# A change to a kernel

A Trainium2 kernel in raw Bass. Each change is traced through the code before it is run; then its result is given, and at the end why.

## The inputs

From the reference program:

~~~python
D_MODEL = 1024
BATCH = 1
SEQ = 1024
DEPTH = 2
DEC_BATCH = 1
DEC_SEQ = 64
PAST_LEN = 512
CHUNK = 64
QBLK = 128
N_A = DEPTH // 2
N_B = DEPTH - N_A
H_A = 8
DK_A = 64
DV_A = 2 * DK_A
QA = H_A * 2 * DK_A
H_B = 16
KV_B = 4
G_B = H_B // KV_B
DH_B = 64
D_FF = 2816
CONV_W = 3
PLE_DIM = 256
N_BUCKETS = 32
MAX_DIST = 128
EPS = 1e-6
NEG = -1e30
kernel_name = "yoco_diffattn_fox_stream_step"
_drawn_inputs = setup_inputs
def setup_inputs(seed: int = 0) -> dict:
    key = jax.random.key(seed)
    ks = jax.random.split(key, 32)
    def nrm(k, shape, scale):
        return jax.random.normal(k, shape, jnp.float32) * scale
    D = D_MODEL
    return {
        'x_prompt': nrm(ks[0], (BATCH, SEQ, D), 1.0),
        'x_sample': nrm(ks[1], (DEC_BATCH, DEC_SEQ, D), 1.0),
        'p_prompt': nrm(ks[2], (DEPTH, BATCH, SEQ, PLE_DIM), 1.0),
        'p_sample': nrm(ks[3], (DEPTH, DEC_BATCH, DEC_SEQ, PLE_DIM), 1.0),
        'cache_a_k': nrm(ks[4], (N_A, DEC_BATCH, H_A, PAST_LEN, 2 * DK_A), 1.0),
        'cache_a_v': nrm(ks[5], (N_A, DEC_BATCH, H_A, PAST_LEN, DV_A), 1.0),
        'cache_b_k': nrm(ks[6], (DEC_BATCH, KV_B, PAST_LEN, DH_B), 1.0),
        'cache_b_v': nrm(ks[7], (DEC_BATCH, KV_B, PAST_LEN, DH_B), 1.0),
        'cache_b_logf': jax.nn.log_sigmoid(nrm(ks[8], (DEC_BATCH, H_B, PAST_LEN), 1.0) + 2.0),
        'state_ffn_conv': nrm(ks[9], (DEPTH, DEC_BATCH, CONV_W - 1, 2 * D_FF), 1.0),
        'attn_norm': 1.0 + nrm(ks[10], (DEPTH, D), 0.01),
        'w_qkv_a': nrm(ks[11], (N_A, D, 3 * QA), D ** -0.5),
        'lambda_qk': nrm(ks[12], (N_A, 4, DK_A), 0.1),
        'subln_a': 1.0 + nrm(ks[13], (N_A, DV_A), 0.01),
        'w_o_a': nrm(ks[14], (N_A, H_A * DV_A, D), (H_A * DV_A) ** -0.5),
        'rel_bias': nrm(ks[15], (N_BUCKETS, H_A), 0.5),
        'kv_norm': 1.0 + nrm(ks[16], (D,), 0.01),
        'w_kvf_b': nrm(ks[17], (D, 2 * KV_B * DH_B + H_B), D ** -0.5),
        'b_f': 2.0 + nrm(ks[18], (H_B,), 0.1),
        'w_q_b': nrm(ks[19], (N_B, D, H_B * DH_B), D ** -0.5),
        'w_o_b': nrm(ks[20], (N_B, H_B * DH_B, D), (H_B * DH_B) ** -0.5),
        'ffn_norm': 1.0 + nrm(ks[21], (DEPTH, D), 0.01),
        'w_ffn_in': nrm(ks[22], (DEPTH, D, 2 * D_FF), D ** -0.5),
        'ffn_conv_w': nrm(ks[23], (DEPTH, CONV_W, 2 * D_FF), CONV_W ** -0.5),
        'ffn_conv_b': nrm(ks[24], (DEPTH, 2 * D_FF), 0.01),
        'w_ffn_out': nrm(ks[25], (DEPTH, D_FF, D), D_FF ** -0.5),
        'ple_norm': 1.0 + nrm(ks[26], (DEPTH, D), 0.01),
        'w_ple_gate': nrm(ks[27], (DEPTH, D, D), D ** -0.5),
        'w_ple_proj': nrm(ks[28], (DEPTH, PLE_DIM, D), PLE_DIM ** -0.5),
        'final_norm': 1.0 + nrm(ks[29], (D,), 0.01),
    }
def setup_inputs(seed=0):
    import zlib
    import numpy as np
    out = dict(_drawn_inputs(seed))
    spreads = {}
    factors = {'cache_b_logf': 28.199,
     'attn_norm': 4.536,
     'subln_a': 7.956,
     'kv_norm': 23.065,
     'ffn_norm': 5.054,
     'ffn_conv_b': 7.19,
     'ple_norm': 64.0,
     'final_norm': 34.438,
     'cache_a_k': 8.0,
     'cache_a_v': 8.0,
     'cache_b_k': 3.498,
     'cache_b_v': 5.118,
     'b_f': 3.295}
    for name, (base, spread) in spreads.items():
        noise = np.random.default_rng([zlib.crc32(name.encode()), seed]).standard_normal(out[name].shape)
        drawn = base * np.exp(spread * noise) if base else spread * noise
        out[name] = __import__('jax').numpy.asarray(drawn.astype(out[name].dtype))
    for name, factor in factors.items():
        out[name] = (out[name] * factor).astype(out[name].dtype)
    return out
~~~

## The kernel

This version passes the check below. Parts that the changes do not touch are left out, as marked.

~~~python
from contextlib import ExitStack
import numpy as np
import concourse.bass as bass
from concourse import mybir
F32 = mybir.dt.float32
F32R = mybir.dt.float32r
ALU = mybir.AluOpType
ACT = mybir.ActivationFunctionType
AX = mybir.AxisListType
P = 128
D = 1024
KT = D // P
# ... lines 13 to 18 left out
HA, DVA = 8, 128
# ... lines 20 to 24 left out
SEGS = [(0, 384), (384, 384), (768, 320)]
# ... lines 26 to 65 left out
TILES_A = 72
AT_STEP = (("K", 1), ("Q", 1), ("V", 1), ("K", 2), ("Q", 2), ("V", 2), ("Q", 0), ("K", 0), ("V", 0))
TOKENS = {0: ("V", 0), 1: ("K", 1), 3: ("V", 1), 4: ("K", 2), 5: ("C", 0), 6: ("V", 2), 8: ("K", 0)}
def job_at(n):
    h, t = divmod(n, 9)
    kind, s = AT_STEP[t]
    head = h + (t >= 6)
    return (kind, head, s) if head < HA else None
def job_number(kind, h, s):
    if h == 0 and s == 0:
        return "KQV".index(kind)
    n = AT_STEP.index((kind, s))
    return 3 + 9 * (h - (n >= 6)) + n
# ... lines 79 to 99 left out
TURNED_A = turn_order_a()
# ... lines 101 to 124 left out
def program(nc, x_prompt, x_sample, p_prompt, p_sample, cache_a_k, cache_a_v, cache_b_k, cache_b_v,
# ... lines 126 to 131 left out
    with ctx:
        base = (nc.sbuf_base + 63) // 64 * 64
        names = [0]
        def place(word, shape, dt=F32):
            names[0] += 1
            return nc.alloc_sbuf_tensor_at(f"t{names[0]}", shape, dt, offset=base + 4 * word).ap()
        X0, H0, W0 = 0, KT * T, 3 * KT * T
        x = place(X0, [P, KT, T])
        h_hi = place(H0, [P, KT, T], F32R)
        h_lo = place(H0 + KT * T, [P, KT, T], F32R)
# ... lines 142 to 148 left out
        gains = place(C0 + 384, [P, 64])
# ... lines 150 to 177 left out
        rel_rows = place(S0 + 2832, [P, 8, RELW])
        xtok = [place(S0 + 9216 + 1024 * s, [P, D]) for s in range(4)]
        N0 = S0 + 14944
        sq = [place(N0 + T * s, [P, T]) for s in range(2)]
        acc = place(N0 + 2 * T, [P, T])
        hn = [place(N0 + 384 * s, [P, 384]) for s in range(5)]
        rstd = place(N0 + 3 * T, [P, T])
        q_hi = place(S0, [P, T], F32R)
        q_lo = place(S0 + T, [P, T], F32R)
        k_hi = place(S0 + 2 * T, [P, T], F32R)
        k_lo = place(S0 + 3 * T, [P, T], F32R)
        kc_hi = place(S0 + 4 * T, [P, PAST], F32R)
# ... lines 190 to 203 left out
        p_a = [place(S0 + 10112, [P, 2, 1024]), place(N0, [P, 2, 1024])]
        o_raw = place(N0 + 2048, [P, T])
        o_rest = place(N0 + 2048, [P, T], F32R)
        oa_high = [place(N0 + 2048 + T + 384 * s, [P, 384], F32R) for s in range(2)]
        osq = place(N0 + 3904, [P, P])
# ... lines 209 to 242 left out
        kk_lo = place(N0, [P, NK], F32R)
        ck_raw = place(N0 + 1600, [P, 4, P])
        lcat = place(N0 + 2 * T, [16, PAST + TS])
        yb = place(H0, [P, KT, T])
        ytok = [place(S0 + 1024 * s, [P, D]) for s in range(4)]
        assert 4 * max(N0 + 4 * T, S0 + 17152 + 2 * T) + base <= nc.sbuf_usable_end, (
            4 * (N0 + 4 * T) + base, nc.sbuf_usable_end)
        ps = ctx.enter_context(nc.psum_tensor("ps", [P, 8, 512], F32))
        psf = ps[:, :, :].rearrange("p a b -> p (a b)")
        rel_dram = nc.dram_tensor("rel_rows_dram", [P, 8, RELW], F32, kind="Internal")
        oah_dram = nc.dram_tensor("out_a_high_dram", [P, KT, T], F32, kind="Internal").ap()
        oal_dram = nc.dram_tensor("out_a_low_dram", [P, KT, T], F32, kind="Internal").ap()
# ... lines 255 to 258 left out
        oh_dram = nc.dram_tensor("out_high_dram", [P, KT, T], F32, kind="Internal").ap()
        ol_dram = nc.dram_tensor("out_low_dram", [P, KT, T], F32, kind="Internal").ap()
        def sem(name):
            return ctx.enter_context(nc.semaphore(name))
# ... lines 263 to 271 left out
        sq_done, acc_done, mean_done, rstd_done = sem("sq_done"), sem("acc_done"), sem("mean_done"), sem("rstd_done")
        hn_done, hh_done, hl_done = sem("hn_done"), sem("hh_done"), sem("hl_done")
        q_high, qkv_kept = sem("q_high"), sem("qkv_kept")
        k_high, k_low = sem("k_high"), sem("k_low")
        qkv_loaded, qkv_round, qkv_split, job_done = sem("qkv_loaded"), sem("qkv_round"), sem("qkv_split"), sem("job_done")
        k_rawed, v_rawed, ktok_kept, v_kept = sem("k_rawed"), sem("v_rawed"), sem("ktok_kept"), sem("v_kept")
# ... lines 278 to 285 stand in the diff
        pv_done, o_done, osq_done, orstd_done, on_done = sem("pv_done"), sem("o_done"), sem("osq_done"), sem("orstd_done"), sem("on_done")
        ot_kept = sem("ot_kept")
        add_done = sem("add_done")
# ... lines 289 to 304 left out
        ln_done, oln_done = sem("ln_done"), sem("oln_done")
        c_high, c_low = sem("c_high"), sem("c_low")
        y_turned, y_kept_v, y_kept_a = sem("y_turned"), sem("y_kept_v"), sem("y_kept_a")
# ... lines 308 to 313 stand in the diff
        def stored_a(s, heads):
            return (32 if s == 2 else 16) * heads
        def scored(n, m):
# ... lines 317 to 321 left out
        def _(sp):
            for src, r in ((attn_norm, G_ATTN), (ffn_norm, G_FFN), (ple_norm, G_PLE)):
# ... lines 324 to 344 left out
            def qkv_chunk(kind, h):
                j = 3 * h + kind
                if j:
                    sp.wait_ge(qkv_split, j)
# ... lines 349 to 374 left out
            def store_output_a(h, s):
                a, w = SEGS[s]
                j = 3 * h + s
# ... lines 378 to 386 stand in the diff
            load_cached_keys(0)
            load_cached_values(0)
            sp.wait_ge(rel_stored, 16)
            load_bias(0)
            qkv_chunk(0, 1)
            for h in range(HA):
                store_keys_a(h, 0)
# ... lines 394 to 399 stand in the diff
                if h < HA - 1:
                    load_bias(h + 1)
                store_values_a(h, 1)
# ... lines 403 to 405 left out
                if h < HA - 1:
                    qkv_chunk(1, h + 1)
                    load_cached_keys(h + 1)
                    qkv_chunk(2, h + 1)
                else:
# ... lines 411 to 426 stand in the diff
                c0 = at[f"F{l}"][0]
                def up(c, i, j):
                    for kt in range(2):
# ... lines 430 to 462 left out
            sp.wait_ge(hl_done, 24 * 4)
# ... lines 464 to 492 left out
            def load_output(U):
                sp.dma_start(h_hi[:, U, :].bitcast(F32), oh_dram[:, U, :]).then_inc(o_loaded, 16)
                sp.dma_start(h_lo[:, U, :].bitcast(F32), ol_dram[:, U, :]).then_inc(o_loaded, 16)
# ... lines 496 to 541 left out
        def _(pool):
# ... lines 543 to 549 left out
            def split(c, i=0, per=0, ffn=None):
                slot = c % 2
                if ffn is None:
                    pool.wait_ge(w_loaded[slot], reg(i, 8 * per, 16 * (c // 2 + 1)))
                    if c >= 2:
                        pool.wait_ge(chunk_done, reg(i, per, c - 1))
                    round_up(c, i, per)
                else:
                    pool.wait_ge(w_high_act, reg(i, per, (f_chunks - 1) * ffn + c - (f0, f1)[ffn]))
                take_rest(c)
# ... lines 560 to 564 left out
            def take_rest(c):
                slot = c % 2
                pool.tensor_tensor(w_lo[slot][:, :], w_raw[slot][:, :], w_hi[slot][:, :].bitcast(F32),
                                   ALU.subtract).then_inc(w_split, 1)
            def weigh(c, gain):
# ... lines 570 to 573 left out
                pool.tensor_tensor(rows, rows, gains[:, gain:gain + KT].unsqueeze(2).broadcast_to([P, KT, P]),
                                   ALU.mult).then_inc(w_gained, 1)
# ... lines 576 to 583 left out
            def split_qkv(kind, h):
                j = 3 * h + kind
                pool.wait_ge(qkv_loaded, 16 * (j + 1))
                if h:
                    pool.wait_ge(job_done, job_number("KQV"[kind], h - 1, 2) + 1)
                pool.tensor_tensor(qkv_hi[kind], qkv_raw, zero.broadcast_to([P, CHUNK]), ALU.add).then_inc(qkv_round, 1)
                pool.wait_ge(qkv_round, j + 1)
                pool.tensor_tensor(qkv_lo[kind], qkv_raw, qkv_hi[kind].bitcast(F32), ALU.subtract).then_inc(qkv_split, 1)
            def keys_rest(h, s):
                a, w = SEGS[s]
                pool.wait_ge(k_high, 3 * h + s + 1)
                pool.wait_ge(k_rawed, 3 * h + s + 1)
                pool.tensor_tensor(k_lo[:, a:a + w], k_raw[:, 0:w], k_hi[:, a:a + w].bitcast(F32), ALU.subtract).then_inc(k_low, 1)
            def split_bias(h):
# ... lines 598 to 604 left out
                pool.tensor_tensor(bias_lo, bias_raw, bias_hi.bitcast(F32), ALU.subtract).then_inc(bias_split, 1)
            def split_output_a(h, s):
                a, w = SEGS[s]
                j = 3 * h + s
                pool.wait_ge(ot_kept, 9 * h + 3 * s + 3)
                if h < HA - 1:
                    if j >= 2:
                        pool.wait_ge(oa_stored[(j - 2) % 3], 32 * ((j - 2) // 3 + 1))
                    hi, lo = oa_high[j % 2][:, 0:w], o_rest[:, a:a + w]
                else:
                    pool.wait_ge(job_done, 72)
                    hi, lo = h_hi[:, 7, a:a + w], h_lo[:, 7, a:a + w]
                pool.tensor_tensor(hi, o_raw[:, a:a + w], zero.broadcast_to([P, w]), ALU.add).then_inc(oa_round, 1)
                pool.wait_ge(oa_round, j + 1)
                pool.tensor_tensor(lo, o_raw[:, a:a + w], hi.bitcast(F32), ALU.subtract).then_inc(oa_split, 1)
# ... lines 620 to 623 left out
            for n in range(TILES_A + 4):
# ... lines 625 to 629 left out
                job = job_at(n)
                if h < HA and job is not None and job[0] == "K":
                    keys_rest(job[1], job[2])
                if h < HA - 1 and 4 <= t <= 6:
# ... lines 634 to 643 stand in the diff
            splits(f0 + f_chunks, ck)
            for c in range(ck, cb + 2):
                weigh(c, G_KV if c < cb else G_ATTN + 8)
                round_up(c)
                take_rest(c)
            def split_values(i):
# ... lines 650 to 656 left out
                pool.tensor_tensor(v_both[:, :, 64:P], vb_raw, v_both[:, :, 0:64].bitcast(F32), ALU.subtract).then_inc(v_split, 1)
            def pair_queries(U, s):
                a, w = SEGS[s]
# ... lines 660 to 662 left out
            def split_output(U, s):
                a, w = SEGS[s]
# ... lines 665 to 670 left out
                else:
                    pool.wait_ge(chunk_done, cb + 8)
                    hi, lo = h_hi[:, 7, a:a + w], h_lo[:, 7, a:a + w]
                pool.tensor_tensor(hi, o_rawb[:, a:a + w], zero.broadcast_to([P, w]), ALU.add).then_inc(o_round, 1)
                pool.wait_ge(o_round, j + 1)
                pool.tensor_tensor(lo, o_rawb[:, a:a + w], hi.bitcast(F32), ALU.subtract).then_inc(o_split, 1)
            def scale(n):
                w, c = width_b(n), 2 * (n % 4)
                pool.wait_ge(rz_done, 72 + n + 1)
                for m, scaled in enumerate((scaled0, scaled1)):
                    probs = p_b[n % 3][m][:, 0:w]
                    pool.tensor_tensor(probs, probs, rz[:, c + m:c + m + 1].broadcast_to([P, w]), ALU.mult).then_inc(scaled, 1)
# ... lines 683 to 722 left out
        def _(pe):
# ... lines 724 to 727 left out
            def column_jobs(c, i, per, before=None, first_h=None, segments=(0, 1, 2)):
# ... lines 729 to 731 left out
                for s in segments:
# ... lines 733 to 735 left out
                    for k in range(KT):
                        if first_h is not None:
                            pe.wait_ge(hl_done, first_h + KT * s + k + 1)
# ... lines 739 to 798 left out
            def bank_kept(i):
                kind, index = TURNED_A[i]
                kept = {"P": t_high, "K": ktok_kept, "V": v_kept, "C": kc_low, "O": ot_kept}[kind]
                pe.wait_ge(kept, index + 1)
# ... lines 803 to 811 left out
            def tokens_a(kind, index):
                if kind == "C":
                    pe.wait_ge(kc_loaded, 16 * (index + 1))
# ... lines 815 to 818 left out
                pe.wait_ge(rawed, index + 1)
# ... lines 820 to 827 left out
            def scores_a(n):
# ... lines 829 to 853 left out
                for m in range(2):
                    for c0, c1, _, _, _ in pieces:
                        b0 = max(c0, first)
                        if b0 < c1:
                            for part in (bias_hi, bias_lo):
                                last = pe.matmul(psf[:, 1024 * m + b0:1024 * m + c1], ident_r[:, :], part[:, b0 + o:c1 + o],
                                                 start=False, stop=part is bias_lo, skip_group_check=True)
                    last.then_inc(s_done, 1)
            def values_a(n):
# ... lines 863 to 870 left out
                for g, blocks in enumerate(groups):
                    k = first_turn_a(n) + g
                    pe.wait_ge(t_high, k + 1)
                    for b, (_, vi, r) in enumerate(blocks):
                        v = vc[r:P, vi - 9] if vi >= 9 else v_a[r:P, vi]
                        mm = pe.matmul(ps[:, 6, 0:P], aT[r:P, k % 2, 128 * b:128 * b + 128], v, start=g == 0 and b == 0,
                                       stop=g == len(groups) - 1 and b == len(blocks) - 1, skip_group_check=True)
                    mm.then_inc(pv_done, 1)
            def qkv_job(job, first, end):
                kind, h, s = job
                j = job_number(kind, h, s)
                a, w = SEGS[s]
                c = "KQV".index(kind)
                hi, lo = qkv_hi[c], qkv_lo[c]
                if first == 0:
                    if s == 0:
                        pe.wait_ge(qkv_split, 3 * h + c + 1)
                    if h == 0:
                        pe.wait_ge(hl_done, KT * (s + 1))
                    if j > 3:
                        earlier, eh, es = job_at(j - 4)
                        pe.wait_ge({"K": k_rawed, "Q": qkv_kept, "V": v_rawed}[earlier], 3 * eh + es + 1)
                    else:
                        pe.wait_ge(rel_copied, 8)
                for k in range(first, end):
                    mm = three(ps[:, 7, 0:w], hi[:, 128 * k:128 * k + 128], lo[:, 128 * k:128 * k + 128],
                               h_hi[:, k, a:a + w], h_lo[:, k, a:a + w], k == 0, k == KT - 1)
# ... lines 898 to 912 stand in the diff
                    job = job_at(n) if n < TILES_A else None
                    if 0 <= u < TILES_A:
                        probabilities_a(u)
                    if n < TILES_A:
                        scores_a(n)
                    if job is not None:
                        qkv_job(job, 0, 4)
                    if 0 <= u < TILES_A:
                        values_a(u)
                    if token_at(n) is not None:
                        tokens_a(*token_at(n))
                    if n >= 3:
                        output_a(n - 3)
# ... lines 926 to 936 stand in the diff
                    column_jobs(j, 0, 0, sum_free)
            def scores_b(n, m):
                U, t = divmod(n, 9)
# ... lines 940 to 962 left out
            def values_b(k):
# ... lines 964 to 970 left out
                for b, (_, vi, r) in enumerate(groups[g]):
                    for part in (bT_hi, bT_lo):
                        mm = pe.matmul(ps[:, 6, 0:256], v_both[r:P, vi, :], part[r:P, k % 2, 256 * b:256 * b + 256],
                                       start=g == 0 and b == 0 and part is bT_hi,
                                       stop=g == len(groups) - 1 and b == len(groups[g]) - 1 and part is bT_lo,
                                       skip_group_check=True)
                mm.then_inc(pv_done, 1)
# ... lines 978 to 986 left out
            def queries_b(U, first, end):
                c = cb + U
                for e in range(first, end):
# ... lines 990 to 995 left out
                    mm = three(ps[:, 7, 0:w], w_hi[c % 2][:, 128 * k:128 * k + 128], w_lo[c % 2][:, 128 * k:128 * k + 128],
                               h_hi[:, k, a:a + w], h_lo[:, k, a:a + w], k == 0, k == KT - 1)
                    if k == KT - 1:
                        mm.then_inc(gemm_done if s < 2 else chunk_done, 1)
# ... lines 1000 to 1108 left out
            for b, (a0, _) in enumerate(BLOCKS):
                if b % 3 == 0:
                    pe.wait_ge(hn_done, 24 * 6 + KT * (b // 3 + 1))
# ... lines 1112 to 1119 left out
        def _(act):
# ... lines 1121 to 1134 left out
            def root(n, s):
                a, w = SEGS[s]
                if s == 0:
                    act.preload_act_table_set("natural_log_exp_and_others")
                act.wait_ge(mean_done, 3 * n + s + 1)
                act.activation(rstd[:, a:a + w], ps[:, s, 0:w], ACT.Ln, bias=eps_mean).then_inc(ln_done, 1)
                act.wait_ge(ln_done, 3 * n + s + 1)
                act.activation(rstd[:, a:a + w], rstd[:, a:a + w], ACT.Exp, scale=-0.5).then_inc(rstd_done, 1)
            def high_step(n, j):
                a, w = SEGS[j // KT]
                act.wait_ge(hn_done, 24 * n + j + 1)
                act.activation(h_hi[:, j % KT, a:a + w], hn[j % 5][:, 0:w], ACT.Copy).then_inc(hh_done, 1)
            def norm_high(n):
                for j in range(24):
                    if j in (0, 2, 5):
                        root(n, (0, 2, 5).index(j))
                    high_step(n, j)
# ... lines 1152 to 1168 left out
            act.activation(ident_r, ident, ACT.Copy).then_inc(setup_a, 1)
            act.activation(causal_r, causal_in, ACT.Copy).then_inc(setup_a, 1)
            act.wait_ge(x_kept, 18)
            for k in range(KT):
                square(0, k)
                act.wait_ge(rel_made, k + 1)
                act.activation(rel_rows[:, k, :], ps[:, 4 + k % 4, 0:RELW], ACT.Copy).then_inc(rel_copied, 1)
            act.wait_ge(rel_copied, 8)
            act.dma_start(rel_dram.ap(), rel_rows).then_inc(rel_stored, 16)
# ... lines 1178 to 1184 stand in the diff
                    i = SLOT_A["P", k]
                    w = 128 * len(blocks)
                    act.wait_ge(t_done, i + 1)
                    if k >= 2:
                        act.wait_ge(pv_done, k - 1)
                    act.activation(aT[:, k % 2, 0:w], ps[:, 4 + i % 2, 0:w], ACT.Copy).then_inc(t_high, 1)
# ... lines 1191 to 1205 left out
            def job_kept(kind, h, s):
                a, w = SEGS[s]
                j, i = job_number(kind, h, s), 3 * h + s
                src = ps[:, j if j < 3 else 7, 0:w]
                act.wait_ge(job_done, j + 1)
                if kind == "K":
                    act.activation(k_hi[:, a:a + w], src, ACT.Copy).then_inc(k_high, 1)
                    if i:
                        act.wait_ge(k_low, i)
                        act.wait_ge(t_done, SLOT_A["K", i - 1] + 1)
                    act.activation(k_raw[:, 0:w], src, ACT.Copy).then_inc(k_rawed, 1)
                elif kind == "Q":
                    act.activation(q_hi[:, a:a + w], src, ACT.Copy, scale=0.125).then_inc(q_high, 1)
                else:
                    if i:
                        act.wait_ge(t_done, SLOT_A["V", i - 1] + 1)
                    act.activation(v_raw[:, 0:w], src, ACT.Copy).then_inc(v_rawed, 1)
            def cached_keys_high(h):
                i = SLOT_A["C", h]
                act.wait_ge(t_done, i + 1)
                act.activation(kc_hi, ps[:, 4 + i % 2, 0:PAST], ACT.Copy).then_inc(kc_high, 1)
            def queries_high(U, s, bank):
                a, w = SEGS[s]
# ... lines 1229 to 1232 left out
                for m in range(2):
                    q = act.activation(q_both[0:64, m, a:a + w], ps[64 * m:64 * m + 64, bank, 0:w], ACT.Copy, scale=0.125)
                q.then_inc(q_high, 1)
            def high_b(k):
# ... lines 1237 to 1241 left out
                act.activation(bT_hi[:, k % 2, 0:w], ps[:, 4 + k % 2, 0:w], ACT.Copy).then_inc(t_high, 1)
# ... lines 1243 to 1247 left out
            def output_top(n):
# ... lines 1249 to 1251 left out
                    act.wait_ge(o_done, 72 + n - 1)
                act.activation(o_top[r:r + 64, :, :].rearrange("p m q -> p (m q)"), ps[0:64, 6, 0:256], ACT.Copy).then_inc(o_half, 1)
            act.wait_ge(rel_stored, 16)
# ... lines 1255 to 1273 stand in the diff
                def high(i, per, tile, buf, kt):
                    act.wait_ge(ff_made, reg(i, per, tile + 1))
                    act.activation(ff_hi[buf][:, kt, :], ffr[:, 0:T], ACT.Copy).then_inc(ff_high, 1)
                def weights_high(c, i):
# ... lines 1278 to 1280 left out
                    act.activation(w_hi[slot], w_raw[slot], ACT.Copy).then_inc(w_high_act, 1)
                def up(c, g, i, j, buf, first=False):
                    for q in range(4):
# ... lines 1284 to 1286 left out
                        for s in range(3):
# ... lines 1288 to 1290 left out
                            if s < 2:
                                a, n = SEGS[s]
                                act.activation(ub[:, 2 + a:2 + a + n], ps[:, s, 0:n], ACT.Copy).then_inc(u_kept, 1)
                            else:
# ... lines 1295 to 1302 left out
                                act.activation(ub[:, 2 + 768:2 + 1024], ps[:, 2, 0:256], ACT.Copy)
                                act.activation(ub[:, 1028:1028 + TS], ps[:, 2, 256:320], ACT.Copy).then_inc(u_kept, 1)
# ... lines 1305 to 1314 left out
            def ple(l, n):
# ... lines 1316 to 1323 left out
                for k in range(2):
                    for s, (a, w) in enumerate(SEGS):
                        act.wait_ge(p_turned, 6 * l + 3 * k + s + 1)
                        act.activation(act_hi[:, k, a:a + w], ps[:, 3 * k + s, 0:w], ACT.Copy).then_inc(p_high, 1)
# ... lines 1328 to 1330 left out
                for j in range(24):
# ... lines 1332 to 1337 left out
                    act.activation(pj[:, j // 3, a:a + w], ps[:, 4 + j % 4, 0:w], ACT.Copy).then_inc(pj_kept, 1)
# ... lines 1339 to 1350 left out
            for s in range(3):
                act.wait_ge(k_stored[s], stored_a(s, HA))
                act.wait_ge(v_stored[s], stored_a(s, HA))
# ... lines 1354 to 1372 left out
            def keys_high(p):
                act.wait_ge(kvf_kept, 3 * p + 6)
                act.wait_ge(kk_stored, 32 * p)
                act.activation(kk_hi[:, 0:TP], kvraw[p][:, 0:TP], ACT.Copy).then_inc(kk_high, 1)
                act.activation(kk_hi[:, TP + PAST:NK], kvraw[p][:, TP:T], ACT.Copy).then_inc(kk_high, 1)
                k = KV_TURNS[p] + 3
                act.wait_ge(t_done, len(TURNED_A) + k + 1)
                act.activation(kk_hi[:, TP:TP + PAST], ps[:, 4 + k % 2, 0:PAST], ACT.Copy).then_inc(kk_high, 1)
# ... lines 1381 to 1388 left out
            act.activation(c_first[:, 0:TP], fb[0][:, 0:TP], ACT.Copy, scale=-1.0).then_inc(c_high, 1)
            act.activation(c_first[:, TP:NK], fb[3][:, 0:PAST + TS], ACT.Copy, scale=-1.0).then_inc(c_high, 1)
# ... lines 1391 to 1424 left out
            for b in range(9):
# ... lines 1426 to 1428 left out
                act.activation(ytok[b % 4][:, 512:1024], ps[:, 4 + (2 * b + 1) % 4, :], ACT.Copy).then_inc(y_kept_a, 1)
# ... lines 1430 to 1437 left out
        def _(dve):
# ... lines 1439 to 1466 left out
            def normalise(n, last=False, segments=(0, 1, 2)):
                st, col = n, NORMS[n]
                def low(j):
                    k, (a, w) = j % KT, SEGS[j // KT]
                    dve.wait_ge(hh_done, 24 * n + j + 1)
                    dve.tensor_tensor(h_lo[:, k, a:a + w], hn[j % 5][:, 0:w], h_hi[:, k, a:a + w].bitcast(F32),
                                      ALU.subtract).then_inc(hl_done, 1)
                for j in range(KT * segments[0], KT * segments[-1] + KT):
                    k, (a, w) = j % KT, SEGS[j // KT]
                    if k == 0:
                        dve.wait_ge(rstd_done, 3 * st + j // KT + 1)
                    if j >= 5 and not last:
                        dve.wait_ge(hl_done, 24 * n + j - 4)
                    dst = yb[:, k, a:a + w] if last else hn[j % 5][:, 0:w]
                    if col is None:
                        dve.tensor_tensor(dst, x[:, k, a:a + w], rstd[:, a:a + w], ALU.mult).then_inc(hn_done, 1)
                    else:
                        dve.scalar_tensor_tensor(dst, x[:, k, a:a + w], gains[:, col + k:col + k + 1], rstd[:, a:a + w],
                                                 ALU.mult, ALU.mult).then_inc(hn_done, 1)
                    if j >= 1 and not last:
                        low(j - 1)
                if not last:
                    low(23)
            def norm(n, last=False):
                for k in range(1, KT):
                    add_squares(n, k)
                normalise(n, last)
# ... lines 1494 to 1501 left out
            for n in range(7):
# ... lines 1503 to 1505 left out
                dst = gains[:, 0:64] if n == 0 else conv_c[l][:, 88 * part:88 * part + 88]
                dve.tensor_copy(dst, ps[:, (n + 4) % 8, 0:r]).then_inc(rows_kept, 1)
            lam4 = lam_in.rearrange("p (a b d) -> p a b d", a=2, b=2)
            dve.tensor_tensor(lam_prod.rearrange("p (a d) -> p a d", a=2), lam4[:, :, 0, :], lam4[:, :, 1, :],
                              ALU.mult).then_inc(setup_v, 1)
            dve.wait_ge(setup_v, 1)
# ... lines 1512 to 1518 stand in the diff
            dve.wait_ge(setup_v, 4)
            dve.tensor_scalar(nlam, nlam, LAM_INIT, None, ALU.subtract).then_inc(setup_v, 1)
            dve.wait_ge(setup_v, 5)
# ... lines 1522 to 1528 left out
            def difference(n):
                t = n % 9
                w = 128 * (t + 1) if t < 8 else PAST + TS
                z, c, b = 2 * (n % 2), 2 * (n % 4), n % 2
                probs = p_a[b]
                dve.wait_ge(exp_done, 2 * n + 2)
                dve.reciprocal(rz[:, c:c + 2], zsum[:, z:z + 2]).then_inc(rz_done, 1)
                dve.wait_ge(rz_done, n + 1)
                dve.scalar_tensor_tensor(ratio[:, b:b + 1], zsum[:, z:z + 1], rz[:, c + 1:c + 2], nlam, ALU.mult,
                                         ALU.mult).then_inc(ratio_done, 1)
                dve.wait_ge(ratio_done, n + 1)
                dve.scalar_tensor_tensor(probs[:, 0, 0:w], probs[:, 1, 0:w], ratio[:, b:b + 1], probs[:, 0, 0:w],
                                         ALU.mult, ALU.add).then_inc(diff_done, 1)
# ... lines 1542 to 1546 left out
            def output_scaled(n):
                c, b = 2 * (n % 4), n % 2
                dve.wait_ge(orstd_done, n + 1)
                dve.tensor_scalar(otok[b], otok[b], orstd[:, b:b + 1], rz[:, c:c + 1], ALU.mult, ALU.mult).then_inc(on_done, 1)
            def output_turned(n):
# ... lines 1552 to 1554 left out
                if h and t % 3 == 0:
                    dve.wait_ge(oa_stored[t // 3], 32 * h)
                a, b = (128 * t, 128 * t + 128) if t < 8 else (TP, T)
                dve.tensor_scalar(o_raw[:, a:b], ps[:, 4 + i % 2, P - (b - a):P], gsub, None, ALU.mult).then_inc(ot_kept, 1)
            def tokens_kept(kind, index):
                i = SLOT_A[kind, index]
                src = ps[:, 4 + i % 2, :]
                if kind == "C":
                    dve.wait_ge(kc_high, index + 1)
                    dve.tensor_tensor(kc_lo, src, kc_hi.bitcast(F32), ALU.subtract).then_inc(kc_low, 1)
                    return
                h, s = divmod(index, 3)
# ... lines 1567 to 1571 left out
            def queries_low_a(h, s):
                a, w = SEGS[s]
                j = job_number("Q", h, s)
                dve.wait_ge(q_high, 3 * h + s + 1)
                dve.scalar_tensor_tensor(q_lo[:, a:a + w], ps[:, j if j < 3 else 7, 0:w], 0.125, q_hi[:, a:a + w].bitcast(F32),
                                         ALU.mult, ALU.subtract).then_inc(qkv_kept, 1)
            def queries_low(U, s, bank):
                a, w = SEGS[s]
                dve.wait_ge(q_high, 24 + 3 * U + s + 1)
                for m in range(2):
                    q = dve.scalar_tensor_tensor(q_both[64:P, m, a:a + w], ps[64 * m:64 * m + 64, bank, 0:w], 0.125,
                                                 q_both[0:64, m, a:a + w].bitcast(F32), ALU.mult, ALU.subtract)
                q.then_inc(qkv_kept, 1)
            def low_b(k):
# ... lines 1586 to 1588 left out
                dve.tensor_tensor(bT_lo[:, k % 2, 0:w], ps[:, 4 + k % 2, 0:w], bT_hi[:, k % 2, 0:w].bitcast(F32),
                                  ALU.subtract).then_inc(t_free, 1)
# ... lines 1591 to 1595 left out
            def output_sum(n):
# ... lines 1597 to 1601 left out
                skip, r = 128 - (b - a), 64 * (n % 2)
                for m in range(2):
                    o = dve.tensor_tensor(o_rawb[64 * m:64 * m + 64, a:b], o_top[r:r + 64, m, skip:128],
                                          ps[64:128, 6, 128 * m + skip:128 * m + 128], ALU.add)
# ... lines 1606 to 1627 stand in the diff
                    a, w = SEGS[j % 3]
                    wait_column_job(c0 + j // 3, g0 + 2 * (j // 3), 0, 0, 0, j % 3)
                    dve.tensor_tensor(x[:, j // 3, a:a + w], x[:, j // 3, a:a + w], ps[:, j % 3, 0:w], ALU.add).then_inc(add_done, 1)
                    between(j)
                add_squares(n, KT - 1)
            add_columns(0, 0, 1)
            normalise(1)
            def ffn(l):
# ... lines 1636 to 1640 left out
                def low(i, per, tile, buf, kt):
                    dve.wait_ge(ff_high, reg(i, per, tile + 1))
                    dve.tensor_tensor(ff_lo[buf][:, kt, :], ffr[:, 0:T], ff_hi[buf][:, kt, :].bitcast(F32),
                                      ALU.subtract).then_inc(ff_low, 1)
                def filter_step(q, i, j, step):
# ... lines 1646 to 1651 left out
                    if step == 0:
                        dve.wait_ge(u_kept, reg(i, 12 * j[0], 3 * unit + 3))
                        dve.tensor_scalar(ub[:, 1026:1028], two_columns(cw, n + 176), 1.0, None, ALU.mult).then_inc(pad_done, 1)
                        for kind, a in ((0, TP), (1, T + 2)):
                            dve.tensor_scalar(two_columns(tail, n + 88 * kind), ub[:, a:a + 2], 1.0, None,
                                              ALU.mult).then_inc(tail_set, 1)
                    elif step == 1:
                        dve.wait_ge(pad_done, reg(i, 4 * j[0], unit + 1))
                        dve.tensor_scalar(dst, ub[:, 2:T + 4], col(88), col(132), ALU.mult, ALU.add).then_inc(conv_step, 1)
                    elif step == 2:
                        dve.wait_ge(conv_step, reg(i, 12 * j[0], 3 * unit + 1))
                        dve.scalar_tensor_tensor(dst, ub[:, 1:T + 3], col(44), dst, ALU.mult, ALU.add).then_inc(conv_step, 1)
                    else:
                        dve.wait_ge(conv_step, reg(i, 12 * j[0], 3 * unit + 2))
                        dve.scalar_tensor_tensor(dst, ub[:, 0:T + 2], col(0), dst, ALU.mult, ALU.add).then_inc(conv_step, 1)
                def gate_step(q, i, j, step):
                    tile = f0 + 2 * j[1] + q // 2
                    if step == 0:
                        dve.wait_ge(sig_done, reg(i, 2 * j[0], tile + 1))
                        dve.tensor_tensor(cg, cg, sig, ALU.mult).then_inc(gated, 1)
                    else:
# ... lines 1673 to 1675 left out
                        dve.tensor_tensor(ffr[:, TP:T], cg[:, TP + 2:T + 2], cv[:, TP + 2:T + 2],
                                          ALU.mult).then_inc(ff_made, 1)
# ... lines 1678 to 1706 left out
            def ple(l, n):
                c0, g0 = at[f"P{l}"]
                for k in range(2):
                    for s, (a, w) in enumerate(SEGS):
                        dve.wait_ge(p_high, 6 * l + 3 * k + s + 1)
                        dve.tensor_tensor(act_lo[:, k, a:a + w], ps[:, 3 * k + s, 0:w],
                                          act_hi[:, k, a:a + w].bitcast(F32), ALU.subtract).then_inc(p_low, 1)
# ... lines 1714 to 1716 left out
                def sums(i, first=False):
                    for q in range(2):
                        for s, (a, w) in enumerate(SEGS):
# ... lines 1720 to 1723 left out
                            dve.tensor_tensor(pn, pn, gate[:, s, 0:w], ALU.mult).then_inc(gated_pj, 1)
# ... lines 1725 to 1745 left out
            def keys_low(n):
                dve.wait_ge(kk_high, 3 * n + 2)
                for d, k0, w in ((0, 0, TP), (TP, TP + PAST, TS)):
                    dve.tensor_tensor(kk_lo[:, k0:k0 + w], kvraw[n][:, d:d + w], kk_hi[:, k0:k0 + w].bitcast(F32),
                                      ALU.subtract).then_inc(kk_low, 1)
            def keep_turned(n):
# ... lines 1752 to 1757 left out
                if n < 2:
                    k = KV_TURNS[n] + 3
                    dve.wait_ge(kk_high, 3 * n + 3)
                    dve.tensor_tensor(kk_lo[:, TP:TP + PAST], ps[:, 4 + k % 2, 0:PAST], kk_hi[:, TP:TP + PAST].bitcast(F32),
                                      ALU.subtract).then_inc(t_free, 1)
# ... lines 1763 to 1765 left out
            dve.scalar_tensor_tensor(fb[1], fb[0], -1.0, fb[0], ALU.mult, ALU.max).then_inc(lf_step_v, 1)
# ... lines 1767 to 1769 left out
            dve.tensor_scalar(fb[1], fb[3], 1.0, None, ALU.subtract).then_inc(lf_step_v, 1)
# ... lines 1771 to 1780 left out
            dve.tensor_tensor(fb[5], fb[2], fb[5], ALU.mult).then_inc(lf_step_v, 1)
            dve.wait_ge(lf_step_a, 2)
            step(6)
            dve.tensor_tensor(fb[5], fb[4], fb[5], ALU.mult).then_inc(lf_step_v, 1)
            keep_turned(1)
            keep_kv(2)
            dve.scalar_tensor_tensor(fb[1], fb[1], 0.0, fb[2], ALU.is_equal, ALU.mult).then_inc(lf_step_v, 1)
# ... lines 1788 to 1790 left out
            dve.scalar_tensor_tensor(fb[5], fb[0], 0.0, fb[5], ALU.min, ALU.subtract).then_inc(lf_step_v, 1)
# ... lines 1792 to 1804 left out
            dve.scalar_tensor_tensor(c_second[:, 0:TP], fb[0][:, 0:TP], -1.0, c_first[:, 0:TP].bitcast(F32), ALU.mult,
                                     ALU.subtract).then_inc(c_low, 1)
            dve.scalar_tensor_tensor(c_second[:, TP:NK], fb[3][:, 0:PAST + TS], -1.0, c_first[:, TP:NK].bitcast(F32),
                                     ALU.mult, ALU.subtract).then_inc(c_low, 1)
# ... lines 1809 to 1891 left out
~~~

## The check

Each version is built for the chip and then run in the instruction-level simulator with its race detector on. The run must end, and the outputs must be finite and agree with the reference within bounds. A version can fail by a data race, a semaphore race, a deadlock, NaN or inf, wrong values, a read of memory that it has not written, or a refusal by the build. The simulator fills memory that was never written with NaN and refuses most reads of bytes that still belong to an earlier tile.

## Change 1, to the kernel above

~~~diff
--- before.py
+++ after.py
@@ -278,8 +278,9 @@
         kc_loaded, kc_high, kc_low, vc_loaded = sem("kc_loaded"), sem("kc_high"), sem("kc_low"), sem("vc_loaded")
         bias_loaded, bias_masked, bias_round, bias_split = sem("bias_loaded"), sem("bias_masked"), sem("bias_round"), sem("bias_split")
         k_stored, v_stored = [sem(f"k_stored{s}") for s in range(3)], [sem(f"v_stored{s}") for s in range(3)]
-        oa_round, oa_split, oa_loaded = sem("oa_round"), sem("oa_split"), sem("oa_loaded")
+        oa_round, oa_split = sem("oa_round"), sem("oa_split")
         oa_stored = [sem(f"oa_stored{s}") for s in range(3)]
+        oa_loaded = [sem(f"oa_loaded{s}") for s in range(3)]
         t_done, t_high, t_free = sem("t_done"), sem("t_high"), sem("t_free")
         s_done, max_done, exp_done = sem("s_done"), sem("max_done"), sem("exp_done")
         rz_done, ratio_done, diff_done = sem("rz_done"), sem("ratio_done"), sem("diff_done")
@@ -308,6 +309,8 @@
         y_stored = [sem(f"y_stored{s}") for s in range(4)]
         G_ATTN, G_FFN, G_PLE, G_KV, G_FIN = 0, 16, 32, 48, 56
         NORMS = [G_ATTN, G_FFN, G_PLE, None, G_FFN + 8, G_PLE + 8, G_FIN]
+        def first_hn(j):
+            return hn[j % 5] if j < 16 else place(N0 + 2048 + 384 * (j % 3), [P, 384])
         def reg(i, per, const):
             return i * per + const
         TB, FB, HB, VB = len(TURNED_A) + T_KVF, T_KVF, 8 * NG["A"], 8 * NG["A"]
@@ -378,9 +381,13 @@
                 sp.wait_ge(oa_split, j + 1)
                 sp.dma_start(oah_dram[:, h, a:a + w], oa_high[j % 2][:, 0:w].bitcast(F32)).then_inc(oa_stored[s], 16)
                 sp.dma_start(oal_dram[:, h, a:a + w], o_rest[:, a:a + w].bitcast(F32)).then_inc(oa_stored[s], 16)
-            def load_output_a(h):
-                sp.dma_start(h_hi[:, h, :].bitcast(F32), oah_dram[:, h, :]).then_inc(oa_loaded, 16)
-                sp.dma_start(h_lo[:, h, :].bitcast(F32), oal_dram[:, h, :]).then_inc(oa_loaded, 16)
+            def load_output_a(s):
+                a, w = SEGS[s]
+                sp.wait_ge(job_done, job_number("V", 7, s) + 1)
+                sp.wait_ge(oa_stored[s], 32 * 7)
+                for h0, h1 in ((0, 4), (4, 7)):
+                    sp.dma_start(h_hi[:, h0:h1, a:a + w].bitcast(F32), oah_dram[:, h0:h1, a:a + w]).then_inc(oa_loaded[s], 16)
+                    sp.dma_start(h_lo[:, h0:h1, a:a + w].bitcast(F32), oal_dram[:, h0:h1, a:a + w]).then_inc(oa_loaded[s], 16)
             for kind in range(3):
                 qkv_chunk(kind, 0)
             sp.wait_ge(x_kept, 18)
@@ -394,6 +401,8 @@
                 if h:
                     store_output_a(h - 1, 1)
                 store_values_a(h, 0)
+                if h == HA - 1:
+                    load_output_a(0)
                 store_keys_a(h, 1)
                 if h:
                     load_cached_values(h)
@@ -411,16 +420,13 @@
                     sp.wait_ge(job_done, job_number("K", 7, 2) + 1)
                     for c in range(2):
                         columns_chunk(c, 0, 0, w_o_a[0], 128 * c)
+                    load_output_a(1)
                 store_values_a(h, 2)
                 if h < HA - 1:
                     store_output_a(h, 0)
                 if h < HA - 2:
                     qkv_chunk(0, h + 2)
-            sp.wait_ge(job_done, 72)
-            for s in range(3):
-                sp.wait_ge(oa_stored[s], 32 * 7)
-            for h in range(7):
-                load_output_a(h)
+            load_output_a(2)
             for c in range(2, 8):
                 columns_chunk(c, 0, 0, w_o_a[0], 128 * c)
             def ffn(l):
@@ -634,10 +640,10 @@
                     split_qkv(t - 4, h + 1)
                 if h < HA and t == 6:
                     split_output_a(h, 0)
+                if n in (69, 72):
+                    split((n - 69) // 3)
                 if h < HA - 1 and t == 8:
                     split_bias(h + 1)
-            split(0)
-            split(1)
             splits(2, f0 + 1)
             splits(f0 + 1, f0 + f_chunks, 0)
             ck, cb = at["K"][0], at["B"][0]
@@ -898,15 +904,16 @@
                 if end == KT:
                     mm.then_inc(job_done, 1)
             def attention_a():
-                for c in range(3):
-                    pe.wait_ge(qkv_split, c + 1)
-                    pe.wait_ge(ln_done, c + 1)
-                    for k in range(KT):
-                        if c == 0:
-                            pe.wait_ge(hl_done, k + 1)
+                for k in range(KT):
+                    pe.wait_ge(hl_done, k + 1)
+                    for c in range(3):
+                        if k == 0:
+                            pe.wait_ge(qkv_split, c + 1)
+                            pe.wait_ge(ln_done, c + 1)
                         mm = three(ps[:, c, 0:384], qkv_hi[c][:, 128 * k:128 * k + 128], qkv_lo[c][:, 128 * k:128 * k + 128],
                                    h_hi[:, k, 0:384], h_lo[:, k, 0:384], k == 0, k == KT - 1)
-                    mm.then_inc(job_done, 1)
+                        if k == KT - 1:
+                            mm.then_inc(job_done, 1)
                 tokens_a("K", 0)
                 for n in range(TILES_A + 3):
                     u = n - 2
@@ -926,11 +933,11 @@
                     if job is not None:
                         qkv_job(job, 4, KT)
             def project_a():
-                pe.wait_ge(oa_loaded, 16 * 14)
                 for j in range(8):
                     def sum_free(s, j=j):
                         if j == 0:
                             pe.wait_ge(exp_done, 144)
+                            pe.wait_ge(oa_loaded[s], 64)
                             pe.wait_ge(oa_split, 21 + s + 1)
                         else:
                             pe.wait_ge(add_done, 3 * j + s - 2)
@@ -1178,7 +1185,14 @@
             act.wait_ge(setup_v, 2)
             act.activation(lexp, lsum, ACT.Exp).then_inc(setup_a, 1)
             act.wait_ge(setup_g, 5)
-            norm_high(0)
+            def first_high(steps):
+                for j in steps:
+                    if j in (0, 2, 5):
+                        root(0, (0, 2, 5).index(j))
+                    a, w = SEGS[j // KT]
+                    act.wait_ge(hn_done, j + 1)
+                    act.activation(h_hi[:, j % KT, a:a + w], first_hn(j)[:, 0:w], ACT.Copy).then_inc(hh_done, 1)
+            first_high(range(14))
             def probabilities_kept(n):
                 for g, blocks in enumerate(groups_of("A", n % 9)):
                     k = first_turn_a(n) + g
@@ -1255,19 +1269,21 @@
             act.preload_act_table_set("natural_log_exp_and_others")
             for kind in "KQV":
                 job_kept(kind, 0, 0)
+            first_high(range(14, 16))
             for n in range(TILES_A + 3):
                 if 2 <= n < TILES_A + 2:
                     probabilities_kept(n - 2)
                 if n < TILES_A:
                     exponentials_a(n, 0)
                     exponentials_a(n, 1)
+                    if n % 9 == 5:
+                        cached_keys_high(n // 9)
                 if 2 <= n < TILES_A + 2:
                     output_scale(n - 2)
-                if n < TILES_A:
-                    if n % 9 == 5:
-                        cached_keys_high(n // 9)
-                    if job_at(n) is not None:
-                        job_kept(*job_at(n))
+                if n < TILES_A and job_at(n) is not None:
+                    job_kept(*job_at(n))
+                if n < 3:
+                    first_high(range(16 + 3 * n, min(19 + 3 * n, 24)))
             def ffn(l):
                 c0, g0 = at[f"F{l}"]
                 u0, f0 = NU * l, NFF * l
@@ -1512,7 +1528,24 @@
             dve.tensor_reduce(lsum, lam_prod.rearrange("p (a d) -> p a d", a=2), AX.X, ALU.add).then_inc(setup_v, 1)
             for k in range(1, KT):
                 add_squares(0, k)
-            normalise(0)
+            def first_normalised(steps):
+                def low(j):
+                    k, (a, w) = j % KT, SEGS[j // KT]
+                    dve.wait_ge(hh_done, j + 1)
+                    dve.tensor_tensor(h_lo[:, k, a:a + w], first_hn(j)[:, 0:w], h_hi[:, k, a:a + w].bitcast(F32),
+                                      ALU.subtract).then_inc(hl_done, 1)
+                for j in steps:
+                    k, (a, w) = j % KT, SEGS[j // KT]
+                    if k == 0:
+                        dve.wait_ge(rstd_done, j // KT + 1)
+                    if j >= 5:
+                        dve.wait_ge(hl_done, j - 4 if j < 16 else j - 2)
+                    dve.scalar_tensor_tensor(first_hn(j)[:, 0:w], x[:, k, a:a + w], gains[:, G_ATTN + k:G_ATTN + k + 1],
+                                             rstd[:, a:a + w], ALU.mult, ALU.mult).then_inc(hn_done, 1)
+                    if j > steps[0]:
+                        low(j - 1)
+                low(steps[-1])
+            first_normalised(range(14))
             dve.tensor_scalar(gsub, sub_in, (1.0 - LAM_INIT) * float(np.sqrt(DVA)), None, ALU.mult).then_inc(setup_v, 1)
             dve.wait_ge(setup_a, 3)
             dve.tensor_tensor(nlam, lexp[:, 1:2], lexp[:, 0:1], ALU.subtract).then_inc(setup_v, 1)
@@ -1606,22 +1639,28 @@
                 o.then_inc(o_done, 1)
             queries_low_a(0, 0)
             tokens_kept("K", 0)
+            first_normalised(range(14, 16))
             for n in range(TILES_A + 3):
                 if n >= 3:
                     output_scaled(n - 3)
                 if n < TILES_A:
                     maximum_a(n, 0)
                     maximum_a(n, 1)
-                    difference(n)
+                    if n % 9 != 5:
+                        difference(n)
                 if 2 <= n < TILES_A + 2:
                     output_kept(n - 2)
                 if token_at(n) is not None:
                     tokens_kept(*token_at(n))
                 if n >= 3:
                     output_turned(n - 3)
+                if n < TILES_A and n % 9 == 5:
+                    difference(n)
                 job = job_at(n) if n < TILES_A else None
                 if job is not None and job[0] == "Q":
                     queries_low_a(job[1], job[2])
+                if n < 3:
+                    first_normalised(range(16 + 3 * n, min(19 + 3 * n, 24)))
             def add_columns(c0, g0, n):
                 between = squares_between(n)
                 for j in range(24):
~~~

### Trace

1. The hunks, in the order of the diff.
 - Semaphores: scalar `oa_loaded` becomes three, a net gain of two.
 - `first_hn(j)`: `hn[j % 5]` below 16, otherwise a new [P, 384] tile at N0+2048+384*(j%3).
 - SP: `load_output_a` becomes per segment, with four DMAs each, called at three places.
 - Pool: `split(0)` and `split(1)` move to n=69 and n=72.
 - PE: the first three jobs become k-outer over banks 0 to 2; `project_a` waits on `oa_loaded[s]`.
 - ACT and DVE: the first norm is cut into steps 0–13, 14–15, 16–18, 19–21 and 22–23. At n%9==5, `cached_keys_high` moves ahead of `output_scale`, and `difference` moves behind `output_turned`.

2. PE, first jobs. At k=0 PE waits `hl_done` 1, then `qkv_split` and `ln_done` 1, 2, 3 for c=0, 1, 2. Could `ln_done` 3 be stuck behind PE? `root(0, 2)` runs at j=5 on ACT and needs `mean_done` 3 and `hn_done` 5. DVE writes hn 0 to 4 without waiting on PE, so no cycle forms. Three accumulation groups are open at once, but in banks 0, 1 and 2; the Trainium skill (PSUM) states that `first_mm` clears bits only in the bank it writes. `job_done` still rises in order c=0, 1, 2, at k=7.

3. Counts of the split norm. `low` runs for 0–12 and then 13; then 14, 15; 16–18; 19–21; 22, 23. The total is 24, so `normalise(1)` finds its `24 * n` bases. Step 15 waits `hl_done` 11, which is `low(10)`, the last user of hn[0]. Step 19 waits `hl_done` 17, which is `low(16)`, the last user of slot 1. Step 16 waits 14, and its slot has no earlier norm user. `rstd_done` 3 is waited for at j=16.

4. Bytes of the new slots, in words, with T=1088. The slots cover N0+2048..3200. They overlap `acc` (N0+2176..3264), the tail of `sq[1]`, `o_raw` (N0+2048..3136) and the first 64 words of `oa_high[0]`. Is PE still reading `acc` when step 16 writes? `rstd_done` 3 follows `mean_done` 3 through `root`, so those reads have ended. The `sq[1]` data was consumed into `acc` before that mean.

5. Can `o_raw` be written under a live slot? `output_turned(0)` writes it at DVE n=3, after a transpose by PE's `output_a(0)`. PE issues that after `qkv_job(("K", 0, 2), 0, 4)`, which waits `hl_done` 24. All slot reads, ACT's included, precede that count. Pool's write to `oa_high[0]` follows `ot_kept` and so falls later still.

6. Old hn tiles against `p_a[1]` (N0..2048). Steps 14 and 15 use hn[4] and hn[0], read by ACT and DVE late. Tile 1's probabilities are written after scores(1), which PE issues after job ("K", 0, 1) waited `hl_done` 16 at n=0. The chain closes through the score and maximum of tile 1, though the exponential's own wait lines are left out.

7. `rstd` (N0+3264..4352) must outlive the loop's start. Segment 1 is words 3648..4032 and overlaps `osq` (3904..4032) and `oa_high[1]`. Its last reader is step 15, before the loop. Segment 2 is 4032..4352, read until step 23, and starts exactly where `osq` ends. Other placements in lines 209 to 242 are left out; none printed lies there.

8. Deadlock in the first trips. At n=0 ACT does its exponentials, `job_kept(K,0,1)`, then `first_high` 16–18. DVE does maxima, `difference(0)`, `tokens_kept("V",0)`, then steps 16–18. PE's job ("K",0,1) needs `hl_done` 16, reached before either loop. At n=3 job ("K",0,2) needs 24; DVE reaches it at the end of n=2, needing ACT's `first_high` 22–23 after `job_kept(V,0,1)`, whose PE work lies in n=2. No wait points forward.

9. The n%9==5 reorder. DVE now waits `kc_high` before `difference(5)`. ACT runs `cached_keys_high` after the exponentials and needs only PE's tokens for "C". PE issues those after `values_a(3)`, whose `t_high` comes from `probabilities_kept(3)` at the top of ACT's trip. `output_scale(3)` needs `output_kept(3)`, which DVE does before the C tokens. Had `cached_keys_high` stayed behind `output_scale`, that would close too. `difference(5)` is next needed by PE's `probabilities_a(5)` at n=7. Its rz slot, 5%4=1, was last read by `output_scaled(1)` at n=4. The order holds for every head.

10. SP loads. `job_number("V", 7, 0)` is 3+54+8=65, so segment 0 waits `job_done` 66; segments 1 and 2 wait 69 and 72. Does any later job read segment 0? Jobs 66 to 71 are K1, Q1, V1, K2, Q2, V2, so no. `oa_stored[s]` at 224 covers heads 0 to 6, two DMAs of 16 each. `store_output_a(6, 0)` is issued at the end of trip h=6 and `(6, 1)` earlier in h=7, before their waits. The issue line for `(6, 2)` is left out, though the removed code demanded the same 224.

11. The consumer. Four DMAs of 16 give 64, which is the full sum on `oa_loaded[s]`, so a partial count cannot pass. Rows 0–3 and 4–6 are loaded; row 7 is Pool's, under `oa_split` 21+s+1. The wait sits in `sum_free`, beside the existing `oa_split` wait, for each s at j=0.

12. Pool. At n=69, `split_output_a(7, 0)` is printed ahead of `split(0)`; the line that forms h and t is left out, but `t == 6` with h=7 is n=69 under a plain division by 9. That call waits `job_done` 72, so projections no longer read `qkv_hi` or `qkv_lo`. Can Pool stall on `w_loaded`? SP issues chunks 0 and 1 after `job_done(K,7,2)`, with nothing there waiting on later Pool work. Whether `w_hi` or `w_lo` shares bytes with bias tiles still read by scores 70 and 71 stands in left-out lines.

13. Weighing. No printed line gives a race, a cycle or a stale read. The riskiest new access is the hn slots over `o_raw`; PE's `hl_done` wait of 24 ahead of `output_a(0)` closes it. The remaining doubt is the unseen placement around `rstd` segment 2 and the weight tiles. The forecast is a pass.

Verdict before the run: it passes the check (chance of passing: 81 in 100).

### Result

The version read memory that it had not written, or went out of bounds.

~~~text
RuntimeError: Attempt to read data for sbuf tensor t128_16335 (id: 133) accessed memory that's potentially conflicting with
  - t136_20355 (line 137, 
~~~

## Trying a fix

The refused read names tensor `t128_16335`; `t136_20355` is the conflicting one, and its line 137 is the allocation in `place`. The message is cut after that. `first_hn(j)` calls `place` each time it is called for `j >= 16`, so one address receives a new tensor per call. ACT is traced first and calls it eight times, for steps 16 to 23; DVE then calls it again. The numbers 128 and 136 are eight apart, so they likely are ACT's and DVE's tensors for step 16. DVE writes the bytes through its own tensor, and ACT's `activation` reads them through another. DVE's `low` has the same slip, since it makes a third tensor. The waits are sound. Writer and both readers need one shared tensor per slot; allocating three once beside `first_hn` mends every caller.

~~~diff
--- before.py
+++ after.py
@@ -310,6 +310,7 @@
         G_ATTN, G_FFN, G_PLE, G_KV, G_FIN = 0, 16, 32, 48, 56
         NORMS = [G_ATTN, G_FFN, G_PLE, None, G_FFN + 8, G_PLE + 8, G_FIN]
+        late_hn = [place(N0 + 2048 + 384 * s, [P, 384]) for s in range(3)]
         def first_hn(j):
-            return hn[j % 5] if j < 16 else place(N0 + 2048 + 384 * (j % 3), [P, 384])
+            return hn[j % 5] if j < 16 else late_hn[j % 3]
         def reg(i, per, const):
             return i * per + const
~~~

The write and both reads of a step now go through one tensor, and `j % 3` keeps the addresses and the `hl_done` waits unchanged, step 19 behind `low(16)` included. No count moves, and the last slot ends at N0+3200, inside the asserted space. What remains is a fault hidden behind this early stop, above all Pool's earlier `split(0)` at n=69, whose weight tiles may share bytes with bias tiles in left-out placements. That risk is moderate. Chance of passing: 85 in 100.

The patched version passed the check.

The run confirms that the refused read goes away once the three late tiles are placed once. It bears out neither the likely reading of 128 and 136 nor the order in which the engines' code is traced. The patch only quiets the check: addresses, instructions and waits stay as they were, and nothing of the change is given up. The doubt about `split(0)` at n=69 did not show as a second fault. The patched version was not run on a chip.

## Why change 1 failed

The rule comes from the stated check: most reads of bytes that still belong to an earlier tile are refused, whatever the semaphores order. Before the change `hn` was a list placed once, so `hn[j % 5]` gave every engine the same tensor for a slot.

On a chip the read would find the written bytes: the offset is the same and ACT waits `hn_done` before it, `low` waits `hh_done`. By the code only the checker objects; not run on a chip.

The trace in hindsight. Step 1 recorded the deciding fact, that `first_hn` gives "a new [P, 384] tile", and no later step followed it. Step 4 then spoke of slots with byte ranges, and steps 4 and 5 tested overlap with other data only. It was assumed that one address means one tensor.

Asking who writes the bytes under the name that ACT reads would have given no writer at all, for every step from 16 on. `place` does `names[0] += 1` and allocates anew, which the printed code shows.

Step 13 was therefore wrong to say that no doubt remained but unseen placements, since the refused read stands in printed lines. The `hl_done` wait of 24 that it relies on orders the reuse by `o_raw` but says nothing of tensor identity. The counts of step 3 and the byte ranges of step 4 hold, and the patched version keeps both.

To carry over. When a change adds a helper that returns a tile, check whether it allocates on each call: with `place` at a fixed offset, the writer and the reader should use the same tensor object, since this simulator refuses most reads through one tensor of bytes that were last written through another.
